# A change to a kernel

A Trainium2 kernel in Tile. Each change is traced through the code before it is run; then its result is given, and at the end why.

## The inputs

From the reference program:

~~~python
D_MODEL = 1024
BATCH = 1
SEQ = 512
DEPTH = 1
RET_HEADS = 4
RET_DK = 64
RET_DV = 128
RET_QK = RET_HEADS * RET_DK
RET_V = RET_HEADS * RET_DV
CHUNK = 128
FOX_HEADS = 8
FOX_DH = 64
FOX_W = FOX_HEADS * FOX_DH
Q_BLOCK = 128
D_FF = -(-8 * D_MODEL // (3 * 256)) * 256
ROPE_BASE = 10000.0
EPS = 1e-6
IN_SIZES = (RET_QK, RET_QK, RET_V, RET_V, FOX_W, FOX_W, FOX_W, FOX_HEADS, D_MODEL, D_MODEL)
IN_COLS = sum(IN_SIZES)
kernel_name = "hybrid_retention_fox_gated_block"
_drawn_inputs = setup_inputs
def setup_inputs(seed: int = 0) -> dict:
    key = jax.random.key(seed)
    ks = jax.random.split(key, 16)
    f32 = jnp.float32
    nrm = lambda k, shp: jax.random.normal(k, shp, f32)
    L = DEPTH
    return {
        "x": nrm(ks[0], (BATCH, SEQ, D_MODEL)),
        "g_mix": 1.0 + 0.02 * nrm(ks[1], (L, D_MODEL)),
        "w_in": nrm(ks[2], (L, D_MODEL, IN_COLS)) * D_MODEL ** -0.5,
        "b_forget": 1.0 + 0.5 * nrm(ks[3], (L, FOX_HEADS)),
        "g_ret_norm": 1.0 + 0.02 * nrm(ks[4], (L, RET_V)),
        "w_ret_o": nrm(ks[5], (L, RET_V, D_MODEL)) * RET_V ** -0.5,
        "g_fox_q": 1.0 + 0.02 * nrm(ks[6], (L, FOX_DH)),
        "g_fox_k": 1.0 + 0.02 * nrm(ks[7], (L, FOX_DH)),
        "w_fox_o": nrm(ks[8], (L, FOX_W, D_MODEL)) * FOX_W ** -0.5,
        "w_out": nrm(ks[9], (L, D_MODEL, D_MODEL)) * D_MODEL ** -0.5,
        "g_ffn": 1.0 + 0.02 * nrm(ks[10], (L, D_MODEL)),
        "w_gate": nrm(ks[11], (L, D_MODEL, D_FF)) * D_MODEL ** -0.5,
        "w_up": nrm(ks[12], (L, D_MODEL, D_FF)) * D_MODEL ** -0.5,
        "w_down": nrm(ks[13], (L, D_FF, D_MODEL)) * D_FF ** -0.5,
    }
def setup_inputs(seed=0):
    import zlib
    import numpy as np
    out = dict(_drawn_inputs(seed))
    spreads = {}
    factors = {'g_mix': 3.226, 'g_ret_norm': 8.0, 'g_fox_q': 8.0, 'g_fox_k': 8.0, 'g_ffn': 11.645}
    for name, (base, spread) in spreads.items():
        noise = np.random.default_rng([zlib.crc32(name.encode()), seed]).standard_normal(out[name].shape)
        drawn = base * np.exp(spread * noise) if base else spread * noise
        out[name] = __import__('jax').numpy.asarray(drawn.astype(out[name].dtype))
    for name, factor in factors.items():
        out[name] = (out[name] * factor).astype(out[name].dtype)
    return out
~~~

## The kernel

This version passes the check below.

~~~python
import math
from contextlib import ExitStack
import numpy as np
import concourse.bass as bass
import concourse.tile as tile
from concourse import mybir
from concourse._compat import with_exitstack
F32 = mybir.dt.float32
F32R = mybir.dt.float32r
I32 = mybir.dt.int32
BF16 = mybir.dt.bfloat16
AF = mybir.ActivationFunctionType
ALU = mybir.AluOpType
AX = mybir.AxisListType
P = 128
D = 1024
S = 512
NT = S // P
NK = D // P
RH, RDK, RDV = 4, 64, 128
FH, FD = 8, 64
CB = (0, 128, 384, 768, 1280)
DFF = 2816
NF = DFF // P
EPS = 1e-6
WARM = 9
NEG = -1e30
C_GMIX = 0
C_GFFN = C_GMIX + NK
C_BF = C_GFFN + NK
C_GQ = C_BF + FH
C_GK = C_GQ + 1
C_ZETA = C_GK + 1
C_GCH = C_ZETA + RH
C_EARLY = C_GCH + 2
T_ID = 0
T_TRI = T_ID + P
T_MASK = T_TRI + P
C_TAB = T_MASK + P
C_COS = 0
C_SIN = C_COS + NT * 2 * 32
C_DEC = C_SIN + NT * 2 * 32
C_GRET = C_DEC + RH * P
C_XI = C_GRET + RH * RDV
C_LATE = C_XI + 2 * P
@with_exitstack
def block_kernel(ctx: ExitStack, tc, x, xT, c_early, c_tab, c_late, w_qf, w_tok, w_a, w_y, w_o, w_gu, w_dn, out):
    nc = tc.nc
    PS = bass.MemoryType.PSUM
    tt, ts, stt = nc.vector.tensor_tensor, nc.vector.tensor_scalar, nc.vector.scalar_tensor_tensor
    act, mm = nc.scalar.activation, nc.tensor.matmul
    def f32(ap):
        return ap.bitcast(F32)
    cst = tc.alloc_tile_pool(name="cst", bufs=1, side="left")
    wp = tc.alloc_tile_pool(name="wp", bufs=1, side="left")
    hp = tc.alloc_tile_pool(name="hp", bufs=1, side="left")
    ftok = tc.alloc_tile_pool(name="ftok", bufs=1, side="left")
    rtok = tc.alloc_tile_pool(name="rtok", bufs=1, side="left")
    drp = tc.alloc_tile_pool(name="drp", bufs=1, space=bass.MemoryType.DRAM)
    rwk = tc.alloc_tile_pool(name="rwk", bufs=2, side="left")
    sm = ctx.enter_context(tc.tile_pool(name="sm", bufs=2, side="right"))
    orp = tc.alloc_tile_pool(name="orp", bufs=1, side="right")
    ps = tc.alloc_tile_pool(name="ps", bufs=2, space=PS)
    def bank(tag):
        return ps.tile([P, 512], F32, name=tag, tag=tag, bufs=2)
    ce = cst.tile([P, C_EARLY], F32, name="ce")
    warm = cst.tile([P, 512], BF16, name="warm")
    nc.vector.memset(warm, 0.0)
    nc.scalar.copy(out=warm[:, 0:1], in_=warm[:, 1:2])
    nc.sync.dma_start(out=ce, in_=c_early)
    ctab = cst.tile([P, C_TAB], F32, name="ctab")
    ident, tri, mask = (ctab[:, o:o + P] for o in (T_ID, T_TRI, T_MASK))
    def rsqrt(dst, ss, inv_n, shape, nm, pool=None):
        v = (pool or sm).tile(shape, F32, name=nm + "v", tag=nm + "v", bufs=1 if pool else 2)
        yi = (pool or sm).tile(shape, I32, name=nm + "y", tag=nm + "y", bufs=1 if pool else 2)
        a = (pool or sm).tile(shape, F32, name=nm + "a", tag=nm + "a", bufs=1 if pool else 2)
        y = yi.bitcast(F32)
        ts(out=v, in0=ss, scalar1=inv_n, scalar2=EPS, op0=ALU.mult, op1=ALU.add)
        ts(out=yi, in0=v.bitcast(I32), scalar1=1, scalar2=None, op0=ALU.logical_shift_right)
        ts(out=yi, in0=yi, scalar1=-1.0, scalar2=float(0x5F3759DF), op0=ALU.mult, op1=ALU.add)
        for i in range(3):
            stt(out=a, in0=y, scalar=-0.5, in1=y, op0=ALU.mult, op1=ALU.mult)
            tt(out=a, in0=a, in1=v, op=ALU.mult)
            stt(out=dst if i == 2 else y, in0=a, scalar=1.5, in1=y, op0=ALU.add, op1=ALU.mult)
    for _ in range(WARM):
        mm(bank("tp"), lhsT=warm[:, 0:P], rhs=warm, start=True, stop=True)
    WU = 1040
    RAW, WB = 2, 5
    def load_w(src, width=1024):
        raw = wp.tile([P, WU], F32, name="raw", tag="raw", bufs=RAW)
        nc.sync.dma_start(out=raw[:, :width], in_=src)
        return raw
    def split_raw(raw, width=1024, gain=None):
        h = wp.tile([P, WU], F32R, name="wh", tag="wh", bufs=WB)
        l = wp.tile([P, WU], F32R, name="wl", tag="wl", bufs=WB)
        if gain is None:
            nc.scalar.copy(out=h[:, :width], in_=raw[:, :width])
            tt(out=l[:, :width], in0=raw[:, :width], in1=f32(h)[:, :width], op=ALU.subtract)
        else:
            w = width // len(gain)
            for i, g in enumerate(gain):
                sl = slice(i * w, (i + 1) * w)
                act(out=h[:, sl], in_=raw[:, sl], func=AF.Copy, scale=g)
                stt(out=l[:, sl], in0=raw[:, sl], scalar=g, in1=f32(h)[:, sl], op0=ALU.mult, op1=ALU.subtract)
        return h, l
    def split_w(src, width=1024, gain=None):
        return split_raw(load_w(src, width), width, gain)
    def gmix(k):
        return ce[:, C_GMIX + k:C_GMIX + k + 1]
    def gffn(k):
        return ce[:, C_GFFN + k:C_GFFN + k + 1]
    def three(o, sh, sl, mh, ml, first, last):
        mm(o, lhsT=sh, rhs=mh, start=first, stop=False)
        mm(o, lhsT=sh, rhs=ml, start=False, stop=False)
        mm(o, lhsT=sl, rhs=mh, start=False, stop=last)
    def split_ps(src, h, l):
        nc.scalar.copy(out=h, in_=src)
        tt(out=l, in0=src, in1=f32(h), op=ALU.subtract)
    xh = hp.tile([P, NK, S], F32R, name="xh")
    xl = hp.tile([P, NK, S], F32R, name="xl")
    ss1 = cst.tile([P, NT], F32, name="ss1")
    rstd1 = cst.tile([P, NT], F32, name="rstd1")
    xf = [rtok.tile([P, 4, S], F32, name="xf", tag=f"rtok{i}") for i in range(2)]
    xs = [ftok.tile([P, 2, D], F32, name="xs", tag=n) for n in ("qf", "kf")]
    raws = [wp.tile([P, WU], F32, name="raw", tag="raw", bufs=RAW) for u in range(2)]
    spare = ftok.tile([P, 2, 1024], F32, name="spare", tag="vf")
    raws += [spare[:, u, :] for u in range(2)]
    first_units = [[wp.tile([P, WU], F32R, name=n, tag=n, bufs=WB) for n in ("wh", "wl")] for u in range(4)]
    for k in range(NK):
        u, cs = k // 2, slice(k % 2 * 512, k % 2 * 512 + 512)
        raw, xk, (h, l) = raws[u][:, cs], xf[k // 4][:, k % 4, :], first_units[u]
        nc.sync.dma_start(out=raw, in_=w_tok[2, u, :, cs])
        nc.sync.dma_start(out=xk, in_=xT[:, k, :])
        act(out=h[:, cs], in_=raw, func=AF.Copy, scale=gmix(k))
        nc.vector.tensor_copy(out=xh[:, k, :], in_=xk)
        stt(out=l[:, cs], in0=raw, scalar=gmix(k), in1=f32(h)[:, cs], op0=ALU.mult, op1=ALU.subtract)
        tt(out=xl[:, k, :], in0=xk, in1=f32(xh)[:, k, :], op=ALU.subtract)
    accs = [bank(("sc", "av")[t // 2]) for t in range(NT)]
    for k in range(NK):
        h, l = first_units[k // 2]
        cs = slice(k % 2 * 512, k % 2 * 512 + 512)
        for t in range(NT):
            tq = slice(t * P, (t + 1) * P)
            three(accs[t], xh[:, k, tq], xl[:, k, tq], h[:, cs], l[:, cs], k == 0, k == NK - 1)
    ahead = [load_w(w_tok[3, u]) for u in range(2)]
    for t2 in range(2):
        nc.sync.dma_start(out=xs[t2], in_=x[t2 * 256:(t2 + 1) * 256].rearrange("(t p) d -> p t d", p=P))
    for t in range(NT):
        junk = ftok.tile([P, D], BF16, name="junk", tag="sq", bufs=1)
        act(out=junk, in_=xs[t // 2][:, t % 2, :], func=AF.Square, accum_out=ss1[:, t:t + 1])
    rsqrt(rstd1, ss1, 1.0 / D, [P, NT], "n1")
    nc.sync.dma_start(out=ctab, in_=c_tab)
    cl = rtok.tile([P, C_LATE], F32, name="cl")
    nc.sync.dma_start(out=cl, in_=c_late)
    ones = cst.tile([P, P], F32, name="ones")
    nc.gpsimd.memset(ones, 1.0)
    gq = cst.tile([P, 1], F32, name="gq")
    nc.gpsimd.tensor_scalar_mul(gq, ce[:, C_GQ:C_GQ + 1], FD ** -0.5)
    gk = ce[:, C_GK:C_GK + 1]
    def broadcast_cols(r, dst):
        pb = bank("tp")
        for t in range(NT):
            rb = sm.tile([P, P], F32, name="rb", tag="rb")
            ts(out=rb, in0=ones, scalar1=r[:, t:t + 1], scalar2=None, op0=ALU.mult)
            nc.tensor.transpose(out=pb[:, t * P:(t + 1) * P], in_=rb, identity=ident)
        nc.scalar.copy(out=dst, in_=pb)
    def tok_group(src, evac, cuts=((0, 512),), ahead=()):
        width = 2 * cuts[-1][1]
        us = [split_raw(ahead[u] if u < len(ahead) else load_w(src[u], width), width, [gmix(2 * u), gmix(2 * u + 1)]) for u in range(4)]
        us = [(h[:, :width].rearrange("p (k c) -> p k c", k=2), l[:, :width].rearrange("p (k c) -> p k c", k=2)) for h, l in us]
        for t in range(NT):
            tq = slice(t * P, (t + 1) * P)
            accs = []
            for a, b in cuts:
                acc = bank("acc")
                for k in range(NK):
                    h, l = us[k // 2]
                    three(acc[:, :b - a], xh[:, k, tq], xl[:, k, tq], h[:, k % 2, a:b], l[:, k % 2, a:b], k == 0, k == NK - 1)
                accs.append(acc)
            evac(t, accs)
    def evac_to(dst, func):
        def f(t, accs):
            act(out=dst[:, t, :], in_=accs[0], func=func, scale=rstd1[:, t:t + 1])
        return f
    rz = rtok.tile([P, NT, 512], F32, name="rz", tag="rz")
    vr = rtok.tile([P, NT, 512], F32, name="vr", tag="rtok0")
    gs = rtok.tile([P, NT, 512], F32, name="gs", tag="rtok1")
    for t in range(NT):
        evac_to(rz, AF.Copy)(t, accs[t:])
    tok_group(w_tok[3], evac_to(vr, AF.Copy), ahead=ahead)
    tok_group(w_tok[4], evac_to(gs, AF.Silu))
    orh = orp.tile([P, RH, S], F32R, name="orh")
    orl = orp.tile([P, RH, S], F32R, name="orl")
    cosv = cl[:, C_COS:C_SIN].rearrange("p (t a o d) -> p t a o d", t=NT, a=2, o=1)
    sinv = cl[:, C_SIN:C_DEC].rearrange("p (t a o d) -> p t a o d", t=NT, a=2, o=1)
    dec = cl[:, C_DEC:C_GRET]
    gret = cl[:, C_GRET:C_XI]
    xiT = cl[:, C_XI:C_LATE].rearrange("p (a q) -> p a q", a=2)
    st = None
    for t in range(NT):
        gp = nc.gpsimd
        z5 = rz[:, t, :].rearrange("p (a h s d) -> p a h s d", a=2, h=RH, s=2)
        z1, z2 = z5[:, :, :, 0, :], z5[:, :, :, 1, :]
        c = cosv[:, t].broadcast_to([P, 2, RH, 32])
        s = sinv[:, t].broadcast_to([P, 2, RH, 32])
        rot = rwk.tile([P, 512], F32, name="rot", tag="rot")
        r5 = rot.rearrange("p (a h s d) -> p a h s d", a=2, h=RH, s=2)
        ta = rwk.tile([P, 2, RH, 32], F32, name="ta", tag="ta", bufs=1)
        tb = rwk.tile([P, 2, RH, 32], F32, name="tb", tag="tb", bufs=1)
        gp.tensor_tensor(out=ta, in0=z1, in1=c, op=ALU.mult)
        gp.tensor_tensor(out=tb, in0=z2, in1=s, op=ALU.mult)
        gp.tensor_tensor(out=r5[:, :, :, 0, :], in0=ta, in1=tb, op=ALU.subtract)
        td = rwk.tile([P, 2, RH, 32], F32, name="td", tag="ta", bufs=1)
        tcc = rwk.tile([P, 2, RH, 32], F32, name="tcc", tag="tb", bufs=1)
        gp.tensor_tensor(out=tcc, in0=z1, in1=s, op=ALU.mult)
        gp.tensor_tensor(out=td, in0=z2, in1=c, op=ALU.mult)
        gp.tensor_tensor(out=r5[:, :, :, 1, :], in0=tcc, in1=td, op=ALU.add)
        kz = rwk.tile([P, 256], F32, name="kz", tag="kz")
        gp.tensor_tensor(out=kz.rearrange("p (h d) -> p h d", h=RH), in0=rot[:, 256:512].rearrange("p (h d) -> p h d", h=RH),
                         in1=ce[:, C_ZETA:C_ZETA + RH].rearrange("p (h o) -> p h o", o=1).broadcast_to([P, RH, RDK]), op=ALU.mult)
        gp.tensor_tensor(out=gs[:, t, :], in0=gs[:, t, :], in1=gret, op=ALU.mult)
        rT = rwk.tile([P, 6, P], F32, name="rT", tag="rT")
        pt = bank("tp")
        for j in range(4):
            nc.tensor.transpose(out=pt[:, j * P:(j + 1) * P], in_=rot[:, j * P:(j + 1) * P], identity=ident)
        nc.scalar.copy(out=rT[:, 0:4, :], in_=pt.rearrange("p (j q) -> p j q", j=4))
        tt(out=rT[:, 4:6, :], in0=rT[:, 0:2, :], in1=xiT, op=ALU.mult)
        sT = rwk.tile([P, 512], F32, name="sT", tag="sT")
        o = [None, None]
        for e in range(2):
            rows = slice(e * 64, (e + 1) * 64)
            sp = bank("sc")
            for a in range(2):
                mm(sp[:, a * P:(a + 1) * P], lhsT=rT[rows, 2 + a, :], rhs=rT[rows, a, :], start=True, stop=True)
            tt(out=sT[:, e * 256:(e + 1) * 256], in0=sp[:, 0:256], in1=dec[:, e * 256:(e + 1) * 256], op=ALU.mult)
            o[e] = bank("av")
            for a in range(2):
                h = 2 * a + e
                os = slice(a * P, (a + 1) * P)
                mm(o[e][:, os], lhsT=sT[:, (2 * e + a) * P:(2 * e + a + 1) * P], rhs=vr[:, t, h * P:(h + 1) * P], start=True, stop=t == 0)
                if t:
                    mm(o[e][:, os], lhsT=rT[rows, 4 + a, :], rhs=st[rows, a, :], start=False, stop=True)
        o = [o[h % 2][:, (h // 2) * P:(h // 2 + 1) * P] for h in range(RH)]
        if t < NT - 1:
            kv = bank("tp")
            for h in range(RH):
                rows = slice((h % 2) * 64, (h % 2 + 1) * 64)
                mm(kv[rows, (h // 2) * P:(h // 2 + 1) * P], lhsT=kz[:, h * RDK:(h + 1) * RDK], rhs=vr[:, t, h * P:(h + 1) * P], start=True, stop=True)
            sn = rwk.tile([P, 2, P], F32, name="sn", tag="sn")
            if t == 0:
                nc.vector.tensor_copy(out=sn, in_=kv[:, 0:256].rearrange("p (a e) -> p a e", a=2))
            else:
                for a in range(2):
                    stt(out=sn[:, a, :], in0=st[:, a, :], scalar=ce[:, C_GCH + a:C_GCH + a + 1], in1=kv[:, a * P:(a + 1) * P], op0=ALU.mult, op1=ALU.add)
            st = sn
        mv = sm.tile([P, RH, 2], F32, name="mv", tag="mv")
        bs = sm.tile([P, RH, 6], F32, name="bs", tag="bs")
        r4 = sm.tile([P, RH], F32, name="r4", tag="r4")
        for h in range(RH):
            nc.vector.bn_stats(out=bs[:, h, :], in_=o[h])
            nc.vector.bn_aggr(out=mv[:, h, :], in_=bs[:, h, :])
        rsqrt(r4, mv[:, :, 1], 1.0, [P, RH], "n4")
        og = rwk.tile([P, 512], F32, name="og", tag="og", bufs=1)
        for h in range(RH):
            hs = slice(h * P, (h + 1) * P)
            ts(out=og[:, hs], in0=o[h], scalar1=mv[:, h, 0:1], scalar2=r4[:, h:h + 1], op0=ALU.subtract, op1=ALU.mult)
        tt(out=og, in0=og, in1=gs[:, t, :], op=ALU.mult)
        pt = bank("tp")
        for h in range(RH):
            nc.tensor.transpose(out=pt[:, h * P:(h + 1) * P], in_=og[:, h * P:(h + 1) * P], identity=ident)
        tq = slice(t * P, (t + 1) * P)
        split_ps(pt.rearrange("p (h q) -> p h q", h=RH), orh[:, :, tq], orl[:, :, tq])
    vf = ftok.tile([P, NT, FH * FD], F32, name="vf", tag="vf")
    qf = ftok.tile([P, NT, FH * FD], F32, name="qf", tag="qf")
    kf = ftok.tile([P, NT, FH * FD], F32, name="kf", tag="kf")
    fz = ftok.tile([P, NT, FH], F32, name="fz")
    def norm_heads(z):
        sq = ftok.tile([P, 512], F32, name="sq", tag="sq", bufs=1)
        act(out=sq, in_=z, func=AF.Square)
        s8 = sm.tile([P, FH], F32, name="s8", tag="s8")
        r8 = sm.tile([P, FH], F32, name="r8", tag="r8")
        nc.vector.tensor_reduce(out=s8, in_=sq.rearrange("p (h d) -> p h d", h=FH), axis=AX.X, op=ALU.add)
        rsqrt(r8, s8, 1.0 / FD, [P, FH], "n8")
        z3 = z.rearrange("p (h d) -> p h d", h=FH)
        nc.gpsimd.tensor_tensor(out=z3, in0=z3, in1=r8.rearrange("p (h o) -> p h o", o=1).broadcast_to([P, FH, FD]), op=ALU.mult)
    def evac_qf(t, accs):
        a, b = accs
        sc = rstd1[:, t:t + 1]
        act(out=qf[:, t, 0:256], in_=a[:, 0:256], func=AF.Copy, scale=sc)
        act(out=qf[:, t, 256:512], in_=b[:, 0:256], func=AF.Copy, scale=sc)
        stt(out=fz[:, t, :], in0=b[:, 256:264], scalar=sc, in1=ce[:, C_BF:C_BF + FH], op0=ALU.mult, op1=ALU.add)
        norm_heads(qf[:, t, :])
    def evac_kf(t, accs):
        act(out=kf[:, t, :], in_=accs[0], func=AF.Copy, scale=rstd1[:, t:t + 1])
        norm_heads(kf[:, t, :])
    tok_group(w_qf, evac_qf, ((0, 256), (256, 520)))
    fzf = fz.rearrange("p t h -> p (t h)")
    fa = ftok.tile([P, NT * FH], F32, name="fa")
    lf = ftok.tile([P, NT, FH], F32, name="lf")
    lff = lf.rearrange("p t h -> p (t h)")
    stt(out=fa, in0=fzf, scalar=-1.0, in1=fzf, op0=ALU.mult, op1=ALU.max)
    act(out=fa, in_=fa, func=AF.Exp, scale=-1.0)
    act(out=fa, in_=fa, func=AF.Ln, bias=1.0)
    stt(out=lff, in0=fzf, scalar=0.0, in1=fa, op0=ALU.min, op1=ALU.subtract)
    cps = bank("tp")
    mm(cps[:, :NT * FH], lhsT=tri, rhs=lff, start=True, stop=False)
    for j in range(NT - 1):
        mm(cps[:, (j + 1) * FH:NT * FH], lhsT=ones, rhs=lf[:, j:j + 1, :].broadcast_to([P, NT - 1 - j, FH]), start=False, stop=j == NT - 2)
    cs = ftok.tile([P, NT, FH], F32, name="cs")
    nc.vector.tensor_copy(out=cs, in_=cps[:, 0:NT * FH].rearrange("p (t h) -> p t h", t=NT))
    pc = bank("tp")
    for t in range(NT):
        nc.tensor.transpose(out=pc[0:FH, t * P:(t + 1) * P], in_=cs[:, t, :], identity=ident)
    cT = ftok.tile([FH, S], F32, name="cT")
    nc.vector.tensor_scalar_mul(cT, pc[0:FH, :], -1.0)
    cd = drp.tile([FH, S], F32, name="cd")
    nc.sync.dma_start(out=cd, in_=cT)
    tok_group(w_tok[1], evac_kf)
    rwk.release()
    rtok.release()
    fwk = tc.alloc_tile_pool(name="fwk", bufs=2, side="left")
    ofp = tc.alloc_tile_pool(name="ofp", bufs=1, side="right")
    sgp = tc.alloc_tile_pool(name="sgp", bufs=1, side="right")
    r1 = sgp.tile([P, S], F32, name="r1")
    ofh = ofp.tile([P, 4, S], F32R, name="ofh")
    ofl = ofp.tile([P, 4, S], F32R, name="ofl")
    def fox_bias(h):
        cb = fwk.tile([P, CB[-1]], F32, name="cb", tag="cb", bufs=2)
        for i in range(NT):
            nc.sync.dma_start(out=cb[:, CB[i]:CB[i + 1]], in_=cd[h:h + 1, :(i + 1) * P].broadcast_to([P, (i + 1) * P]))
        for i in range(NT):
            d = slice(CB[i + 1] - P, CB[i + 1])
            nc.gpsimd.tensor_tensor(out=cb[:, d], in0=cb[:, d], in1=mask, op=ALU.add)
        return cb
    def fox_scores(a):
        tq = [fwk.tile([P, S], F32R, name="tq", tag=f"tq{e}", bufs=1) for e in range(2)]
        tk = [fwk.tile([P, S], F32R, name="tk", tag=f"tk{e}", bufs=1) for e in range(2)]
        kl = fwk.tile([P, S], F32R, name="kl", tag="kl", bufs=1)
        ra, rb = slice(0, FD), slice(FD, P)
        pk = bank("tp")
        for t in range(NT):
            nc.tensor.transpose(out=pk[:, t * P:(t + 1) * P], in_=kf[:, t, a * P:(a + 1) * P], identity=ident)
        pq = bank("tp")
        for t in range(NT):
            nc.tensor.transpose(out=pq[:, t * P:(t + 1) * P], in_=qf[:, t, a * P:(a + 1) * P], identity=ident)
        for e, (r, o) in enumerate(((ra, rb), (rb, ra))):
            act(out=tk[e][r], in_=pk[r], func=AF.Copy, scale=gk[r])
            act(out=tq[e][r], in_=pq[r], func=AF.Copy, scale=gq[r])
            act(out=tk[e][o], in_=pk[r], func=AF.Copy, scale=gk[r])
            stt(out=kl[r], in0=pk[r], scalar=gk[r], in1=f32(tk[e])[r], op0=ALU.mult, op1=ALU.subtract)
            stt(out=tq[e][o], in0=pq[r], scalar=gq[r], in1=f32(tq[e])[r], op0=ALU.mult, op1=ALU.subtract)
        pTs = []
        for e, r in enumerate((ra, rb)):
            cb = fox_bias(2 * a + e)
            pT = fwk.tile([P, 5 * 384], F32, name="pT", tag="pT", bufs=3)
            pTs.append(pT)
            for i in range(NT):
                n = (i + 1) * P
                m = max(n, 256)
                qs = slice(i * P, n)
                sc = bank("sc")
                mm(sc[:, :m], lhsT=tq[e][:, qs], rhs=tk[e][:, :m], start=True, stop=False)
                mm(sc[:, :m], lhsT=tq[e][r, qs], rhs=kl[r, :m], start=False, stop=True)
                pr = fwk.tile([P, S], F32, name="pr", tag="pr", bufs=3)
                nm = sm.tile([P, 1], F32, name="nm", tag="nm", bufs=4)
                rs = sm.tile([P, 1], F32, name="rs", tag="rs", bufs=4)
                ri = sm.tile([P, 1], F32, name="ri", tag="ri", bufs=4)
                nc.vector.tensor_tensor_reduce(out=pr[:, :n], in0=cb[:, CB[i]:CB[i + 1]], in1=sc[:, :n], scale=-1.0, scalar=3e38,
                                               op0=ALU.add, op1=ALU.min, accum_out=nm)
                act(out=pr[:, :n], in_=pr[:, :n], func=AF.Exp, scale=-1.0, bias=nm, accum_out=rs)
                nc.vector.reciprocal(out=ri, in_=rs)
                ts(out=pr[:, :n], in0=pr[:, :n], scalar1=ri, scalar2=None, op0=ALU.mult)
                pt = bank("tp")
                for j in range(i + 1):
                    nc.tensor.transpose(out=pt[:, j * P:(j + 1) * P], in_=pr[:, j * P:(j + 1) * P], identity=ident)
                dst = pT_block(pT, i)
                src = pt[:, :n].rearrange("p (j q) -> p j q", j=i + 1)
                if i == 3:
                    nc.vector.tensor_copy(out=dst, in_=src)
                else:
                    nc.scalar.copy(out=dst, in_=src)
        return pTs
    def pT_block(pT, i):
        return pT[:, i * P:i * P + (i + 1) * 384].rearrange("p (j c) -> p j c", c=384)[:, :, 0:P]
    def fox_values(a, pTs):
        av = bank("av")
        for j in range(NT):
            for e in range(2):
                mm(av[e * FD:(e + 1) * FD, j * P:], lhsT=vf[:, j, (2 * a + e) * FD:(2 * a + e + 1) * FD],
                   rhs=pTs[e][:, j * 512:j * 384 + 512], start=j == 0, stop=j == NT - 1)
        split_ps(av, ofh[:, a, :], ofl[:, a, :])
    pTs = fox_scores(0)
    tok_group(w_tok[0], evac_to(vf, AF.Copy))
    broadcast_cols(rstd1, r1)
    fox_values(0, pTs)
    for a in range(1, 4):
        fox_values(a, fox_scores(a))
    def feat(src_units, mh, ml, nk, m2, acc):
        kk = 0
        for h, l in src_units:
            hv, lv = (v[:, :1024].rearrange("p (k c) -> p k c", k=4) for v in (h, l))
            for k in range(4):
                fs = slice(m2 * P, (m2 + 1) * P)
                three(acc, hv[:, k, fs], lv[:, k, fs], mh[:, kk, :], ml[:, kk, :], kk == 0, kk == nk - 1)
                kk += 1
    sig = {}
    def gates(mp):
        for g in range(2):
            us = [split_w(w_a[g, mp, u], 1024, [gmix(4 * u + i) for i in range(4)]) for u in range(2)]
            for m2 in range(2):
                acc = bank("acc")
                feat(us, xh, xl, NK, m2, acc)
                sg = sgp.tile([P, S], F32, name="sg", tag="sg", bufs=5)
                tt(out=sg, in0=acc, in1=r1, op=ALU.mult)
                sig[g, 2 * mp + m2] = sg
    gates(0)
    fwk.release()
    ftok.release()
    mgp = tc.alloc_tile_pool(name="mgp", bufs=1, side="left")
    mgh = mgp.tile([P, NK, S], F32R, name="mgh")
    mgl = mgp.tile([P, NK, S], F32R, name="mgl")
    for mp in range(4):
        if mp > 0:
            gates(mp)
        ur = [split_w(w_y[0, mp])]
        uf = [split_w(w_y[1, mp])]
        for m2 in range(2):
            m = 2 * mp + m2
            ar = bank("sc")
            feat(ur, orh, orl, 4, m2, ar)
            af = bank("av")
            feat(uf, ofh, ofl, 4, m2, af)
            s0, s1 = sig[0, m], sig[1, m]
            act(out=s0, in_=s0, func=AF.Sigmoid)
            act(out=s1, in_=s1, func=AF.Sigmoid)
            tt(out=s0, in0=ar, in1=s0, op=ALU.mult)
            tt(out=s1, in0=af, in1=s1, op=ALU.mult)
            tt(out=s0, in0=s0, in1=s1, op=ALU.add)
            nc.scalar.copy(out=mgh[:, m, :], in_=s0)
            tt(out=mgl[:, m, :], in0=s0, in1=f32(mgh)[:, m, :], op=ALU.subtract)
    sgp.release()
    ofp.release()
    orp.release()
    xp = tc.alloc_tile_pool(name="xp", bufs=1, side="right")
    xgh = xp.tile([P, NK, S], F32R, name="xgh")
    xgl = xp.tile([P, NK, S], F32R, name="xgl")
    x1 = xp.tile([P, NK, S], F32, name="x1")
    r2 = xp.tile([P, S], F32, name="r2")
    sqs = xp.tile([P, S], F32, name="sqs")
    for mp in range(4):
        us = [split_w(w_o[mp, u]) for u in range(2)]
        for m2 in range(2):
            m = 2 * mp + m2
            acc = bank(("acc", "av")[m2])
            feat(us, mgh, mgl, NK, m2, acc)
            xn = x1[:, m, :]
            tt(out=xn, in0=acc, in1=f32(xl)[:, m, :], op=ALU.add)
            tt(out=xn, in0=xn, in1=f32(xh)[:, m, :], op=ALU.add)
            act(out=xgh[:, m, :], in_=xn, func=AF.Copy, scale=gffn(m))
            stt(out=xgl[:, m, :], in0=xn, scalar=gffn(m), in1=f32(xgh)[:, m, :], op0=ALU.mult, op1=ALU.subtract)
            sq2 = xp.tile([P, S], F32, name="sq2", tag="sq2", bufs=2)
            act(out=sq2 if m else sqs, in_=xn, func=AF.Square)
            if m:
                nc.gpsimd.tensor_tensor(out=sqs, in0=sqs, in1=sq2, op=ALU.add)
    pb = bank("tp")
    mm(pb, lhsT=ones, rhs=sqs, start=True, stop=True)
    rsqrt(r2, pb, 1.0 / D, [P, S], "n2", xp)
    mgp.release()
    hp.release()
    fp = tc.alloc_tile_pool(name="fp", bufs=1, side="left")
    pf = fp.tile([P, NF, S], F32, name="pf")
    turn = 0
    for fp2 in range(NF // 2):
        gts = []
        us = [split_w(w_gu[0, fp2, u]) for u in range(2)]
        for m2 in range(2):
            acc = bank(("acc", "sc", "av")[turn % 3])
            turn += 1
            feat(us, xgh, xgl, NK, m2, acc)
            gt = fp.tile([P, S], F32, name="gt", tag="fa", bufs=5)
            tt(out=gt, in0=acc, in1=r2, op=ALU.mult)
            act(out=gt, in_=gt, func=AF.Silu)
            gts.append(gt)
        us = [split_w(w_gu[1, fp2, u]) for u in range(2)]
        for m2 in range(2):
            acc = bank(("acc", "sc", "av")[turn % 3])
            turn += 1
            feat(us, xgh, xgl, NK, m2, acc)
            up = fp.tile([P, S], F32, name="up", tag="fb", bufs=5)
            tt(out=up, in0=acc, in1=r2, op=ALU.mult)
            nc.gpsimd.tensor_tensor(out=pf[:, 2 * fp2 + m2, :], in0=up, in1=gts[m2], op=ALU.mult)
    accs = [bank(("tp", "acc", "sc", "av")[b // 2]) for b in range(8)]
    TAIL = 4
    parts = []
    def down(k, m):
        h, l, ph, pl = parts[k]
        fs = slice(m * P, (m + 1) * P)
        three(accs[m], h[:, fs], l[:, fs], ph, pl, k == 0, k == NF - 1)
    for k in range(NF):
        h, l = split_w(w_dn[k])
        ph = fp.tile([P, S], F32R, name="ph", tag="fa", bufs=5)
        pl = fp.tile([P, S], F32R, name="pl", tag="fb", bufs=5)
        nc.scalar.copy(out=ph, in_=pf[:, k, :])
        tt(out=pl, in0=pf[:, k, :], in1=f32(ph), op=ALU.subtract)
        parts.append((h, l, ph, pl))
        if k < NF - TAIL:
            for b in range(8):
                down(k, b)
    for m in range(NK):
        for k in range(NF - TAIL, NF):
            down(k, m)
        ot = fp.tile([P, S], F32, name="ot", tag="fa", bufs=5)
        tt(out=ot, in0=accs[m], in1=x1[:, m, :], op=ALU.add)
        nc.sync.dma_start(out=out[m * P:(m + 1) * P, :], in_=ot)
    fp.release()
    xp.release()
    ps.release()
    drp.release()
    wp.release()
    cst.release()
def _constants():
    f = np.float32
    half = RDK // 2
    inv = (f(1.0) / (f(10000.0) ** (np.arange(half, dtype=f) / f(half)))).astype(f)
    ang = (np.arange(S, dtype=f)[:, None] * inv[None, :]).astype(f).astype(np.float64)
    lg = np.log1p(-(2.0 ** (-5.0 - np.arange(RH)))).astype(f)
    idx = np.arange(P, dtype=f)
    ex = lambda a: np.exp(a.astype(f).astype(np.float64)).astype(f)
    def rope(a):
        a = a.astype(f).reshape(NT, P, half).transpose(1, 0, 2)
        return np.stack([a, a * f(RDK ** -0.5)], 2).reshape(P, NT * 2 * half)
    diff = idx[None, :] - idx[:, None]
    dec = [np.where(diff >= 0, ex(np.maximum(diff, 0) * lg[h]), 0).astype(f) for h in range(RH)]
    xi = np.stack([np.concatenate([np.tile(ex((idx + f(1)) * lg[2 * a + e]), (RDK, 1)) for e in range(2)]) for a in range(2)], 1).reshape(P, 2 * P)
    zeta = np.stack([ex((f(P - 1) - idx) * lg[h]) for h in range(RH)], 1)
    gch = ex(f(P) * lg)
    gchp = np.stack([np.repeat(gch[2 * a:2 * a + 2], 64) for a in range(2)], 1)
    tri = np.triu(np.ones((P, P), f))
    mask = np.where(idx[None, :] <= idx[:, None], 0, NEG).astype(f)
    return {
        "ident": np.eye(P, dtype=f), "xi": xi, "zeta": zeta, "gch": gchp, "tri": tri, "mask": mask,
        "cos": rope(np.cos(ang)), "sin": rope(np.sin(ang)), "dec": np.concatenate([dec[0], dec[2], dec[1], dec[3]], 1),
    }
_CONST = _constants()
_OUTS = [((D, S), "float32")]
def _layout(i):
    a = {k: np.asarray(v) for k, v in i.items()}
    f = np.float32
    early = np.concatenate([
        a["g_mix"][0].reshape(NK, P).T, a["g_ffn"][0].reshape(NK, P).T,
        np.broadcast_to(a["b_forget"][0], (P, FH)),
        np.tile(a["g_fox_q"][0], 2)[:, None], np.tile(a["g_fox_k"][0], 2)[:, None], _CONST["zeta"], _CONST["gch"]], 1)
    tab = np.concatenate([_CONST["ident"], _CONST["tri"], _CONST["mask"]], 1)
    late = np.concatenate([_CONST["cos"], _CONST["sin"], _CONST["dec"], np.broadcast_to(a["g_ret_norm"][0], (P, RH * RDV)), _CONST["xi"]], 1)
    w = a["w_in"][0]
    def tok(m):
        return m.reshape(4, 2, P, m.shape[1]).transpose(0, 2, 1, 3).reshape(4, P, -1)
    def fm(m):
        k, n = m.shape
        return m.reshape(k // 512, 4, P, n // 256, 256).transpose(3, 0, 2, 1, 4).reshape(n // 256, k // 512, P, 1024)
    r = {
        "x": a["x"][0], "xT": a["x"][0].T.reshape(NK, P, S).transpose(1, 0, 2),
        "c_early": early, "c_tab": tab, "c_late": late,
        "w_qf": tok(np.concatenate([w[:, 1536:2048], w[:, 3072:3080]], 1)),
        "w_tok": np.stack([tok(w[:, c:c + 512]) for c in (2560, 2048, 0, 512, 1024)]),
        "w_a": np.stack([fm(w[:, 3080:4104]), fm(w[:, 4104:5128])]),
        "w_y": np.stack([fm(a["w_ret_o"][0])[:, 0], fm(a["w_fox_o"][0])[:, 0]]),
        "w_o": fm(a["w_out"][0]),
        "w_gu": np.stack([fm(a["w_gate"][0]), fm(a["w_up"][0])]),
        "w_dn": a["w_down"][0].reshape(NF, P, D),
    }
    return {k: np.ascontiguousarray(v) for k, v in r.items()}
def kernel(**inputs):
    import concourse.bacc as _bacc
    from concourse.bass_utils import run_bass_kernel_spmd as _run
    nc = _bacc.Bacc("TRN2", target_bir_lowering=False, num_devices=1)
    arrays, args = {}, []
    for name, v in _layout(inputs).items():
        arrays[f"in_{name}_dram"] = v
        args.append(nc.dram_tensor(f"in_{name}_dram", v.shape, mybir.dt.from_np(v.dtype), kind="ExternalInput").ap())
    for i, (shape, dtype) in enumerate(_OUTS):
        args.append(nc.dram_tensor(f"out_{i}_dram", shape, mybir.dt.from_np(np.dtype(dtype)), kind="ExternalOutput").ap())
    with tile.TileContext(nc) as tc:
        block_kernel(tc, *args)
    r = _run(nc, [arrays], core_ids=[0])
    return r.results[0]["out_0_dram"].T.reshape(1, S, D)
~~~

## The check

Each version is built for the chip and then run in the instruction-level simulator with its race detector on. The run must end, and the outputs must be finite and agree with the reference within bounds. A version can fail by a data race, a semaphore race, a deadlock, NaN or inf, wrong values, a read of memory that it has not written, or a refusal by the build. The simulator fills memory that was never written with NaN and refuses most reads of bytes that still belong to an earlier tile. Tile gives a tile its slot at its first write; tiles of one tag take their slots in the order in which the code first writes them, while other ready work may be reordered; a deadlock over slots is found when the kernel is built. The race detector takes semaphore waits and drains, with what follows from them, as order. Queue order serves between TensorE's matmuls and transposes, except in the row-tile case below; on another engine it does not order a compute instruction's write after an earlier compute instruction's read, whatever the distance. It also counts as data races, when nothing orders them, two engines on one PSUM bank and 32-partition quadrant, reads included; two matmuls from different row tiles of one tiling mode into one bank and quadrant; and two Pool instructions in which different Q7 cores both read or both write the same 16 partitions, the cores being counted from each operand's start partition. A wait on an engine's compute instruction covers its earlier compute instructions. Most reads of SBUF or PSUM bytes last written under another tensor's name are refused, padding included.

## Change 1, to the kernel above

~~~diff
--- before.py
+++ after.py
@@ -49,6 +49,8 @@
     PS = bass.MemoryType.PSUM
     tt, ts, stt = nc.vector.tensor_tensor, nc.vector.tensor_scalar, nc.vector.scalar_tensor_tensor
     act, mm = nc.scalar.activation, nc.tensor.matmul
+    def after(ins, prev):
+        tc.add_manual_dep(ins.ins, prev.ins.name, mybir.DependencyInfo(mybir.DependencyClass.NoSync, mybir.DependencyReason.DATA), reason="tables")
     def f32(ap):
         return ap.bitcast(F32)
     cst = tc.alloc_tile_pool(name="cst", bufs=1, side="left")
@@ -85,7 +87,7 @@
     for _ in range(WARM):
         mm(bank("tp"), lhsT=warm[:, 0:P], rhs=warm, start=True, stop=True)
     WU = 1040
-    RAW, WB = 2, 5
+    RAW, WB, SG = 2, 5, 5
     def load_w(src, width=1024):
         raw = wp.tile([P, WU], F32, name="raw", tag="raw", bufs=RAW)
         nc.sync.dma_start(out=raw[:, :width], in_=src)
@@ -346,7 +348,7 @@
         for e, (r, o) in enumerate(((ra, rb), (rb, ra))):
             act(out=tk[e][r], in_=pk[r], func=AF.Copy, scale=gk[r])
             act(out=tq[e][r], in_=pq[r], func=AF.Copy, scale=gq[r])
-            act(out=tk[e][o], in_=pk[r], func=AF.Copy, scale=gk[r])
+            nc.gpsimd.tensor_copy(out=tk[e][o], in_=f32(tk[e])[r])
             stt(out=kl[r], in0=pk[r], scalar=gk[r], in1=f32(tk[e])[r], op0=ALU.mult, op1=ALU.subtract)
             stt(out=tq[e][o], in0=pq[r], scalar=gq[r], in1=f32(tq[e])[r], op0=ALU.mult, op1=ALU.subtract)
         pTs = []
@@ -367,7 +369,7 @@
                 ri = sm.tile([P, 1], F32, name="ri", tag="ri", bufs=4)
                 nc.vector.tensor_tensor_reduce(out=pr[:, :n], in0=cb[:, CB[i]:CB[i + 1]], in1=sc[:, :n], scale=-1.0, scalar=3e38,
                                                op0=ALU.add, op1=ALU.min, accum_out=nm)
-                act(out=pr[:, :n], in_=pr[:, :n], func=AF.Exp, scale=-1.0, bias=nm, accum_out=rs)
+                last_exp = act(out=pr[:, :n], in_=pr[:, :n], func=AF.Exp, scale=-1.0, bias=nm, accum_out=rs)
                 nc.vector.reciprocal(out=ri, in_=rs)
                 ts(out=pr[:, :n], in0=pr[:, :n], scalar1=ri, scalar2=None, op0=ALU.mult)
                 pt = bank("tp")
@@ -379,7 +381,7 @@
                     nc.vector.tensor_copy(out=dst, in_=src)
                 else:
                     nc.scalar.copy(out=dst, in_=src)
-        return pTs
+        return pTs, last_exp
     def pT_block(pT, i):
         return pT[:, i * P:i * P + (i + 1) * 384].rearrange("p (j c) -> p j c", c=384)[:, :, 0:P]
     def fox_values(a, pTs):
@@ -389,12 +391,13 @@
                 mm(av[e * FD:(e + 1) * FD, j * P:], lhsT=vf[:, j, (2 * a + e) * FD:(2 * a + e + 1) * FD],
                    rhs=pTs[e][:, j * 512:j * 384 + 512], start=j == 0, stop=j == NT - 1)
         split_ps(av, ofh[:, a, :], ofl[:, a, :])
-    pTs = fox_scores(0)
+    pTs, last_exp = fox_scores(0)
     tok_group(w_tok[0], evac_to(vf, AF.Copy))
     broadcast_cols(rstd1, r1)
     fox_values(0, pTs)
     for a in range(1, 4):
-        fox_values(a, fox_scores(a))
+        pTs, last_exp = fox_scores(a)
+        fox_values(a, pTs)
     def feat(src_units, mh, ml, nk, m2, acc):
         kk = 0
         for h, l in src_units:
@@ -410,7 +413,7 @@
             for m2 in range(2):
                 acc = bank("acc")
                 feat(us, xh, xl, NK, m2, acc)
-                sg = sgp.tile([P, S], F32, name="sg", tag="sg", bufs=5)
+                sg = sgp.tile([P, S], F32, name="sg", tag="sg", bufs=SG)
                 tt(out=sg, in0=acc, in1=r1, op=ALU.mult)
                 sig[g, 2 * mp + m2] = sg
     gates(0)
@@ -431,8 +434,8 @@
             af = bank("av")
             feat(uf, ofh, ofl, 4, m2, af)
             s0, s1 = sig[0, m], sig[1, m]
-            act(out=s0, in_=s0, func=AF.Sigmoid)
-            act(out=s1, in_=s1, func=AF.Sigmoid)
+            for sg in (s0, s1):
+                after(act(out=sg, in_=sg, func=AF.Sigmoid), last_exp)
             tt(out=s0, in0=ar, in1=s0, op=ALU.mult)
             tt(out=s1, in0=af, in1=s1, op=ALU.mult)
             tt(out=s0, in0=s0, in1=s1, op=ALU.add)
~~~

### Trace

**Step 1. The hunks, in order.**
- `after(ins, prev)`: a new helper that records a NoSync edge through `tc.add_manual_dep`. It touches no buffer.
- `RAW, WB, SG = 2, 5, 5`: names a third constant.
- `nc.gpsimd.tensor_copy(out=tk[e][o], in_=f32(tk[e])[r])` replaces an ACT read of `pk[r]`. It touches tags `tk0` and `tk1` (bufs=1), the Pool queue and one PSUM read of bank tag `tp`.
- `last_exp = act(... AF.Exp ...)`, and `fox_scores` returns a pair. Both callers unpack it.
- `bufs=SG` on tag `sg`.
- Each of the two Sigmoids gets an edge to `last_exp`.

**Step 2. Names and pools.** SG is 5 and the old literal was 5, so tag `sg` keeps five slots. `pTs, last_exp = fox_scores(0)` precedes `fox_values(0, pTs)`, and the loop for a = 1, 2, 3 unpacks in the same way. At the merge loop `last_exp` is the Exp of a=3, e=1, i=3. In `for sg in (s0, s1)` the name `sg` rebinds a local of `block_kernel`, while `gates` has its own `sg`. Nothing moves.

**Step 3. Could the new edges make a cycle?** The edge runs from a Sigmoid to an Exp that was traced earlier, both on ACT. Exp needs `pr` and `nm`, which come from `cb` and `sc`. Does any of these wait for a Sigmoid? `sg` slots do: `gates(1)` needs four tiles and five slots exist, so some are freed only after `tt(out=s0, in0=s0, in1=s1, ...)` of mp=0. No Exp reads an `sg` tile, however, and every Exp of pairs 0 to 3 precedes `gates(0)` in the code. PSUM tags `sc` and `av` are first written in code order, so merge tiles cannot take slots ahead of score tiles. The edge points backward in trace order, and no path returns. No semaphore is added by a NoSync edge, and none is needed because the Sigmoid's data come from `tt(out=sg, in0=acc, in1=r1, ...)`, which Tile tracks.

**Step 4. Are the copy's operands legal and the values equal?** For e=0, `r` is 0:64 and `o` is 64:128. The input is SBUF, `tk[0][0:64]`, [64, 512] at 4 bytes. The output is `tk[0][64:128]`, also SBUF. The Trainium skill's GPSIMD page bars Pool from PSUM, and `pk` is no longer the operand, so that rule is met. The bytes read were written under the same tile by `act(out=tk[e][r], in_=pk[r], ...)`. Formerly the other half was the same `pk[r]` times `gk[r]`; now it is a copy of that already rounded product. Rounding a rounded F32R value again changes nothing. The half is written before the first `mm(sc[:, :m], lhsT=tq[e][:, qs], rhs=tk[e][:, :m], ...)`, and Tile sees that read. For e=1 the halves swap: input 64:128, output 0:64. Values and initialisation hold.

**Step 5. Which Q7 cores do the copy?** The check counts cores from each operand's start partition.
- e=0: core 0 reads 0–15, up to core 3 reading 48–63; core 0 writes 64–79, up to core 3 writing 112–127.
- e=1: core 0 reads 64–79, up to core 3 reading 112–127; cores 0–3 write 0–63.

Between the two copies, reads lie in different halves and so do writes, hence this pair shares no partitions in one direction.

The neighbours on Pool are the mask adds of `fox_bias`: `nc.gpsimd.tensor_tensor(out=cb[:, d], in0=cb[:, d], in1=mask, op=ALU.add)`, over all 128 partitions from 0. There core 4 reads and writes 64–79, and core 7 reads and writes 112–127.

So the e=0 copy has core 0 writing 64–79 where a mask add has core 4 writing 64–79. The e=1 copy has core 0 reading 64–79 where the mask add has core 4 reading them. The check names both patterns as a race when nothing orders the two Pool instructions. Its rule speaks of partitions, not of bytes.

**Step 6. Does a wait order them for a=0?** The copy waits for ACT's `tk[0][0:64]`, which waits for the PE transposes of `kf`. Those wait for the Pool multiply in `norm_heads`, so earlier full-width Pool work is ordered before the copy. The mask adds of heads 0 and 1 wait for the `cb` DMA, which waits for `cd` and for the space taken from the released pools. `cd` comes from `cT`, from the `cps` chain, and never from `tk`.

If the copies are queued first, no wait of the first mask add covers them. If the adds are queued first, ACT's write of `tk` does not come after them either. Queue order is not a substitute: the GPSIMD page of the Trainium skill warns that consecutive Pool instructions are no barrier between Q7 cores. Tile's dependencies come from tile accesses, and `cb` and `tk` are different tiles, so the printed lines give no edge.

**Step 7. A middle pair and the last.** For a=1, `tk` is reused, so the copies come after the a=0 score matmuls. Late `sc` reuse puts earlier reduces, and hence most earlier mask adds, behind them. Yet head 2's adds wait on head 0's `cb` readers (two slots), not on the a=1 copies. For a=3, head 6 takes head 4's slot and head 7 takes head 5's. Head 5's reduces follow the a=2 copies through the matmuls, but nothing ties heads 6 and 7 to the a=3 copies. The open pairing recurs each time.

**Step 8. Remaining Pool work.** The `sqs` additions depend on `xn`, through `mgh`, `ofh` and the score matmuls, which read every `tk`. Those are ordered behind the copies. The rotary work precedes `orh` and has no printed tie to the `tk` copies by tile, but the `norm_heads` wait covers earlier Pool instructions.

**Step 9. Weighing.** The table edges and the constant are harmless, and the values are kept. The fault met first should be the shifted Pool copy against a full-width mask add: different cores write 64–127 (e=0) or read 64–127 (e=1), with neither queue position giving a wait. The remaining doubt is whether the builder adds a Pool wait for this by itself, which the printed lines do not show. The forecast is a data race.

Verdict before the run: it fails with a data race (chance of passing: 32 in 100).

### Result

The version passed the check.

## Why change 1 passed

A near version was refused by the build:

~~~text
ValueError: Not enough space for pool "sgp" with 14 kb per partition, max_allocated=0 in MemoryType.SB. There was 12.5 kb per partition left
  Pool allocated at kernel.py:325
  line 587, in kernel: block_kernel(tc, *args)
~~~

From that version to this one:

~~~diff
--- before.py
+++ after.py
@@ -88,5 +88,5 @@
         mm(bank("tp"), lhsT=warm[:, 0:P], rhs=warm, start=True, stop=True)
     WU = 1040
-    RAW, WB, SG = 2, 5, 6
+    RAW, WB, SG = 2, 5, 5
     def load_w(src, width=1024):
         raw = wp.tile([P, WU], F32, name="raw", tag="raw", bufs=RAW)
~~~

The place the near run shows to be tight is pool `sgp`, allocated on the right side while `ofp`, `orp` and the left pools stand. It holds `r1`, [128, 512] F32 or 2 KiB per partition, and the `sg` tiles of 2 KiB each. With `SG` at 6 that is 2 + 12 = 14 KiB, the "14 kb" of the message, against 12.5 left. `RAW, WB, SG = 2, 5, 5` makes it 2 + 10 = 12 KiB, which fits with 0.5 KiB over. The old kernel wrote the same 5 as a literal. The deciding rule, that a pool must fit the space left, comes from the message.

The tables edges run from later Sigmoids back to an earlier Exp on ACT, and no Exp waits, for data or for a slot, on anything behind a Sigmoid, so they close no cycle. The replaced copy reads SBUF, not `pk`, and takes bytes already written by `act(out=tk[e][r], in_=pk[r], func=AF.Copy, scale=gk[r])`.

The copy's cores do differ from those of the mask adds on partitions 64–127. The check counts such a pair by partitions, reads included, so the absence of shared bytes between `tk` and `cb` does not clear it. The detector reported nothing, so by the check's rule something orders the pair; the code writes no wait of its own, so the order likely comes from waits that Tile generates. The run does not print them, and the pass settles nothing about the chip.

The trace in hindsight. Step 6 went wrong. The core count in step 5 and its reading of the check are right, but step 6 concluded that "the printed lines give no edge" because `cb` and `tk` are different tiles. That assumed, unchecked, that Tile orders Pool instructions only through shared tiles. The printed code shows no hand-written semaphore, so every wait is Tile's; the missing edge was inferred, never shown. What the lines did show is that every true dependency of the copy, on `tk[e][r]` and to the score matmuls, goes through one tile that Tile tracks.

Step 7's "open pairing recurs" and step 9's ranking fall with it. Step 2 closed `SG` rightly against the literal 5 but did not note that one more slot of 2 KiB matters. The trace's suspected race was not reported for this version; on a chip it is not run.

To carry over. When a slot count becomes a named constant, compare it with the literal it replaces and multiply by the tile's bytes. When a Pool copy shifts partitions under Tile, count its cores, but do not forecast a race from a missing wait that Tile may generate.
